# A change to a kernel

A Trainium2 kernel in Tile for eight cores. Each change is traced through the code before it is run; then its result is given, and at the end why.

## The inputs

From the reference program:

~~~python
D_MODEL = 2048
BATCH = 1
SEQ = 512
DEPTH = 1
N_BRANCH = 4
BRANCH_WIDTH = D_MODEL // 4
LRU_WIDTH = BRANCH_WIDTH
LRU_BLOCKS = 8
LRU_BLOCK_DIM = LRU_WIDTH // LRU_BLOCKS
LRU_CONV = 4
LRU_C = 8.0
POOL_WIDTH = BRANCH_WIDTH
POOL_WINDOWS = (2, 4, 8, 16)
POOL_GROUPS = 4
POOL_GROUP_DIM = POOL_WIDTH // POOL_GROUPS
SCONV_WIDTH = BRANCH_WIDTH
SCONV_K = 3
ATTN_HEADS = 8
HEAD_DIM = BRANCH_WIDTH // ATTN_HEADS
ATTN_WIDTH = ATTN_HEADS * HEAD_DIM
Q_BLOCK = 128
D_FF = 4 * D_MODEL
EPS = 1e-6
IN_SIZES = (LRU_WIDTH, POOL_WIDTH, 3 * SCONV_WIDTH, 3 * ATTN_WIDTH, ATTN_HEADS, N_BRANCH * D_MODEL)
N_IN = sum(IN_SIZES)
kernel_name = "hybrid_gated_parallel_mixers"
_drawn_inputs = setup_float32
def setup_float32(seed: int = 0) -> dict:
    key = jax.random.key(0)
    ks = jax.random.split(key, 24)
    L, D, W = DEPTH, D_MODEL, BRANCH_WIDTH
    nrm = lambda k, shape, fan: jax.random.normal(k, shape, jnp.float32) * (fan ** -0.5)
    u = jax.random.uniform(ks[9], (L, LRU_WIDTH), jnp.float32, 0.9, 0.999)
    a0 = u ** (1.0 / LRU_C)
    return {
        "x": jax.random.normal(ks[0], (BATCH, SEQ, D), jnp.float32),
        "norm_mix_g": 1.0 + 0.1 * jax.random.normal(ks[1], (L, D), jnp.float32),
        "w_in": nrm(ks[2], (L, D, N_IN), D),
        "lru_conv_w": nrm(ks[3], (L, LRU_CONV, LRU_WIDTH), LRU_CONV),
        "lru_conv_b": 0.02 * jax.random.normal(ks[4], (L, LRU_WIDTH), jnp.float32),
        "lru_wr": nrm(ks[5], (L, LRU_BLOCKS, LRU_BLOCK_DIM, LRU_BLOCK_DIM), LRU_BLOCK_DIM),
        "lru_br": 0.02 * jax.random.normal(ks[6], (L, LRU_WIDTH), jnp.float32),
        "lru_wi": nrm(ks[7], (L, LRU_BLOCKS, LRU_BLOCK_DIM, LRU_BLOCK_DIM), LRU_BLOCK_DIM),
        "lru_bi": 0.02 * jax.random.normal(ks[8], (L, LRU_WIDTH), jnp.float32),
        "lru_lambda": jnp.log(a0) - jnp.log1p(-a0),
        "pool_w": nrm(ks[10], (L, POOL_GROUPS, POOL_GROUP_DIM, POOL_GROUP_DIM), POOL_GROUP_DIM),
        "pool_scale": 1.0 + 0.1 * jax.random.normal(ks[11], (L, POOL_WIDTH), jnp.float32),
        "sconv_w": nrm(ks[12], (L, SCONV_K, SCONV_WIDTH), SCONV_K),
        "q_norm_g": 1.0 + 0.1 * jax.random.normal(ks[13], (L, HEAD_DIM), jnp.float32),
        "k_norm_g": 1.0 + 0.1 * jax.random.normal(ks[14], (L, HEAD_DIM), jnp.float32),
        "forget_b": jax.random.uniform(ks[15], (L, ATTN_HEADS), jnp.float32, 1.0, 5.0),
        "w_branch": nrm(ks[16], (L, N_BRANCH, W, D), W),
        "w_out": nrm(ks[17], (L, D, D), D),
        "norm_mlp_g": 1.0 + 0.1 * jax.random.normal(ks[18], (L, D), jnp.float32),
        "w_mlp_up": nrm(ks[19], (L, D, D_FF), D),
        "w_mlp_down": nrm(ks[20], (L, D_FF, D), D_FF),
    }
def setup_float32(seed=0):
    import zlib
    import numpy as np
    out = dict(_drawn_inputs(seed))
    spreads = {}
    factors = {'lru_br': 45.046, 'lru_bi': 31.647, 'q_norm_g': 4.929, 'k_norm_g': 5.051}
    for name, (base, spread) in spreads.items():
        noise = np.random.default_rng([zlib.crc32(name.encode()), seed]).standard_normal(out[name].shape)
        drawn = base * np.exp(spread * noise) if base else spread * noise
        out[name] = __import__('jax').numpy.asarray(drawn.astype(out[name].dtype))
    for name, factor in factors.items():
        out[name] = (out[name] * factor).astype(out[name].dtype)
    return out
def setup_inputs():
    return {k: jnp.asarray(v).astype(jnp.bfloat16) for k, v in setup_float32(0).items()}
~~~

## The kernel

This version passes the check below.

~~~python
import contextlib
import numpy as np
import ml_dtypes
from concourse import mybir
import concourse.bass as bass
BF = mybir.dt.bfloat16
F32 = mybir.dt.float32
AF = mybir.ActivationFunctionType
OP = mybir.AluOpType
AX = mybir.AxisListType
AXS = ("core_a", "core_b", "hbm")
GROUPS = [list(range(8))]
PAT = "R p f -> S p R f"
EPS = 1e-6
def input_shard_spec():
    return {
        "x": (None, None, AXS),
        "norm_mix_g": (None, AXS),
        "norm_mlp_g": (None, AXS),
        "lru_conv_w": (None, None, AXS),
        "lru_conv_b": (None, AXS),
        "lru_br": (None, AXS),
        "lru_bi": (None, AXS),
        "lru_lambda": (None, AXS),
        "lru_wr": (None, AXS, None, None),
        "lru_wi": (None, AXS, None, None),
        "sconv_w": (None, None, AXS),
        "forget_b": (None, AXS),
        "w_branch": (None, None, None, AXS),
        "w_out": (None, None, AXS),
        "w_mlp_up": (None, None, AXS),
        "w_mlp_down": (None, None, AXS),
    }
def _consts():
    p = np.arange(128)[:, None]
    j = np.arange(128)[None, :]
    ident = (p == j).astype(np.float32)
    one = np.ones((128, 2), np.float32)
    mask = np.where(j > p, -1e30, 0.0).astype(np.float32)
    halves = np.zeros((128, 2), np.float32)
    halves[0:64, 0] = 1.0
    halves[64:128, 1] = 1.0
    cst = np.concatenate([mask, halves, one], 1).astype(ml_dtypes.bfloat16)
    bands = []
    for w in (2, 4, 8, 16):
        inside = (j - p >= 0) & (j - p < w)
        d = inside / w - ident
        d0 = inside / np.minimum(j + 1, w) - ident
        prev = ((j + 128 - p) < w) / w
        bands.append(np.concatenate([d0, prev, 0 * d, 0 * d, d, prev], 1))
    band = np.concatenate(bands, 0).astype(ml_dtypes.bfloat16)
    return ident.astype(ml_dtypes.bfloat16), cst, band
def kernel(tc, ins, outs):
    nc = tc.nc
    V, A, T, S, G = nc.vector, nc.scalar, nc.tensor, nc.sync, nc.gpsimd
    out = outs[0]
    w_in = ins["w_in"]
    id_np, cst_np, band_np = _consts()
    id_d = nc.inline_tensor(id_np, name="id_np")
    cst_d = nc.inline_tensor(cst_np, name="cst_np")
    hot_d = nc.inline_tensor(np.eye(8, dtype=np.float32).astype(ml_dtypes.bfloat16), name="hot_np")
    band_d = nc.inline_tensor(band_np, name="band_np")
    pid = S.partition_id()
    st = contextlib.ExitStack()
    with st:
        st.enter_context(tc.manual_schedule())
        P = st.enter_context(tc.tile_pool(name="P", bufs=1, side="left"))
        PS = st.enter_context(tc.tile_pool(name="PS", bufs=1, space=bass.MemoryType.PSUM))
        e1 = contextlib.ExitStack()
        E1 = e1.enter_context(tc.tile_pool(name="E1", bufs=1, side="right"))
        e2 = contextlib.ExitStack()
        E2 = e2.enter_context(tc.tile_pool(name="E2", bufs=1, side="left"))
        def mm(name):
            return PS.tile([128, 512], F32, name=name, tag="mm", bufs=4)
        def sm(name):
            return PS.tile([128, 512], F32, name=name, tag="sm", bufs=3)
        SLOT = {"gW0": 0, "wA": 1, "wB": 2, "gW1": 3, "gW2": 4, "gW3": 5,
                "upW0": 0, "upW1": 1, "upW2": 2, "upW3": 3, "dW0": 4, "dW1": 5}
        def ring(name):
            return P.tile([128, 4096], BF, name=name, tag=f"w8{SLOT[name]}", bufs=1)
        cst = P.tile([128, 132], BF, name="cst")
        idt = P.tile([128, 128], BF, name="idt")
        ident = idt[:, :]
        ones1 = cst[:, 130:131]
        maskt = cst[:, 0:128]
        halves = cst[:, 128:130]
        gmix = P.tile([128, 2], BF, name="gmix")
        gmixf = P.tile([128, 2], F32, name="gmixf")
        prm = P.tile([128, 16], BF, name="prm")
        pf = P.tile([128, 16], F32, name="pf")
        prm2 = P.tile([128, 4], BF, name="prm2")
        pf2 = P.tile([128, 4], F32, name="pf2")
        px = P.tile([128, 8], F32, name="px")
        xTo = P.tile([128, 2, 512], BF, name="xTo")
        st1 = P.tile([128, 4], F32, name="st1")
        st1a = P.tile([128, 8, 4], F32, name="st1a")
        rs1 = P.tile([128, 4], F32, name="rs1")
        st2 = P.tile([128, 4], F32, name="st2")
        st2a = P.tile([128, 8, 4], F32, name="st2a")
        rs2 = P.tile([128, 4], F32, name="rs2")
        brW = P.tile([128, 2, 8, 256], BF, name="brW")
        woW = P.tile([128, 16, 256], BF, name="woW")
        mg = P.tile([128, 2, 512], BF, name="mg")
        x1 = P.tile([128, 2, 512], BF, name="x1")
        x1g = P.tile([128, 2, 512], BF, name="x1g")
        x1a = P.tile([128, 2, 8, 512], BF, name="x1a")
        x1n = P.tile([128, 4, 256], BF, name="x1n")
        xTa = E1.tile([128, 2, 8, 512], BF, name="xTa")
        ya = E1.tile([128, 2, 8, 512], BF, name="ya")
        mga = E1.tile([128, 2, 8, 512], BF, name="mga")
        wgs = E1.tile([128, 4, 192], BF, name="wgs")
        psl = E1.tile([128, 4], BF, name="psl")
        pslf = E1.tile([128, 4], F32, name="pslf")
        fp = E1.tile([128, 32], F32, name="fp")
        fpa = E1.tile([128, 8, 32], F32, name="fpa")
        tg = E1.tile([128, 2, 4, 512], BF, name="tg")
        xn = E2.tile([128, 4, 256], BF, name="xn", tag="xn")
        xg = E2.tile([128, 2, 512], BF, name="xg", tag="xg")
        wz = E2.tile([128, 512], BF, name="wz")
        gWv = lambda t: t[:].rearrange("p (j r c) -> p j r c", j=2, r=8)
        gW = [gWv(ring("gW0"))]
        wA = ring("wA")[:].rearrange("p (i k c) -> p i k c", i=2, k=16)
        wB = ring("wB")[:].rearrange("p (i k c) -> p i k c", i=2, k=16)
        wT = [wB[:, 0], wA[:, 0], wA[:, 1]]
        wBx = wB[:, 1].rearrange("p k c -> p (k c)")
        wbp = wBx[:, 0:1024].rearrange("p (g c) -> p g c", g=4)
        wg = wBx[:, 1024:1536].rearrange("p (g c) -> p g c", g=4)
        gW += [gWv(ring(f"gW{b}")) for b in range(1, 4)]
        wV = E2.tile([128, 16, 128], BF, name="wV")
        band = E2.tile([128, 768], BF, name="band")
        wf = E2.tile([128, 2, 8], BF, name="wf")
        hot = E2.tile([128, 8], BF, name="hot")
        wrp = E2.tile([128, 128], BF, name="wrp")
        V.memset(prm[:], 0.0)
        V.memset(prm2[:], 0.0)
        V.memset(wz[:], 0.0)
        xv = ins["x"][0].rearrange("(t p) d -> p t d", p=128)
        S.dma_start(out=xn[:], in_=xv)
        A.dma_start(out=idt[:], in_=id_d[:, :])
        col = lambda ap: ap.rearrange("o c -> c o")
        A.dma_start(out=gmix[:], in_=ins["norm_mix_g"][0].rearrange("(j p) -> p j", p=128))
        def gcols(b, j):
            src = w_in[0, :, bass.ds(pid * 256 + (4104 + b * 2048), 256)].rearrange("(r j p) c -> p r j c", j=2, p=128)
            return src[:, :, j, :]
        def wcols(c0, n=64):
            return w_in[0, :, bass.ds(pid * 64 + c0, n)].rearrange("(k p) c -> p k c", p=128)
        S.dma_start(out=gW[0][:, 0], in_=gcols(0, 0))
        S.dma_start(out=wf[:], in_=w_in[0, bass.ds(pid * 256, 256), 4096:4104].rearrange("(j p) c -> p j c", p=128))
        c1 = contextlib.ExitStack()
        cc1 = c1.enter_context(tc.collective(
            replica_groups=GROUPS,
            shared_outs=[xTa[:], ya[:], st1a[:], fpa[:], mga[:], x1a[:]], sems=12))
        sem_i = [0]
        def send(cc, dst, src):
            i = sem_i[0]
            sem_i[0] += 1
            n = cc.remote_dma_broadcast_einops(dst, src, remote_sem=cc.sems[i], repeat=PAT)
            cc.wait_inc(cc.sems[i], n, acquire=[dst])
        G.memset(wrp[:], 0.0)
        scr = mm("scr0")
        def dummy(n):
            for _ in range(n):
                T.matmul(scr[:], wz[:, 0:128], wz[:], start=True, stop=True)
        dummy(5)
        V.tensor_copy(gmixf[:], gmix[:])
        tp = []
        for j in range(2):
            t_ = PS.tile([128, 512], BF, name=f"xtp{j}", tag="sm", bufs=3)
            tp.append(t_)
            for t in range(4):
                T.transpose(t_[:, t * 128:(t + 1) * 128], xn[:, t, j * 128:(j + 1) * 128], ident)
            hv = [slice(0, 256), slice(256, 512)]
            if j == 0:
                for h in hv:
                    V.tensor_scalar(xg[:, j, h], t_[:, h], gmixf[:, j:j + 1], None, OP.mult)
                    send(cc1, xTa[:, 0, :, h], xg[:, 0, h])
                V.memset(gW[0][0:1, 1, 0, 0:1], 0.0)
                V.memset(gW[0][0:1, 1, 4, 0:1], 0.0)
                sqj = E2.tile([128, 256], BF, name="sqj")
                for t in range(4):
                    A.activation(sqj[:], xn[:, t, :], AF.Square, accum_out=st1[:, t:t + 1])
                send(cc1, st1a[:], st1[:])
            else:
                for h in hv:
                    A.activation(xg[:, j, h], t_[:, h], AF.Copy, scale=gmixf[:, j:j + 1])
                    send(cc1, xTa[:, 1, :, h], xg[:, 1, h])
                A.copy(wT[1][0:1, 0, 0:1], gmixf[0:1, 0:1])
        dummy(4)
        psfp = sm("psfp")
        for t in range(4):
            for j in range(2):
                T.matmul(psfp[:, t * 8:t * 8 + 8], xg[:, j, t * 128:(t + 1) * 128], wf[:, j, :], start=j == 0, stop=j == 1)
        V.tensor_copy(fp[:], psfp[:, 0:32])
        send(cc1, fpa[:], fp[:])
        for j in range(2):
            V.tensor_copy(xTo[:, j, :], tp[j][:])
        for q in range(2):
            S.dma_start(out=gW[0][:, 1, q * 4:(q + 1) * 4], in_=gcols(0, 1)[:, q * 4:(q + 1) * 4])
        wA5 = wT[1].rearrange("p (r j) c -> p r j c", j=2)
        for j in range(2):
            for ci, c0 in enumerate((0, 1536)):
                src = w_in[0, :, bass.ds(pid * 64 + c0, 64)].rearrange("(r j p) c -> p r j c", j=2, p=128)
                S.dma_start(out=wA5[:, :, j, ci * 64:(ci + 1) * 64], in_=src[:, :, j, :])
        S.dma_start(out=wT[2][:, :, 0:64], in_=wcols(2048))
        S.dma_start(out=wT[2][:, :, 64:128], in_=wcols(1024))
        S.dma_start(out=wV[:, :, 0:64], in_=wcols(3584))
        S.dma_start(out=wV[:, :, 64:128], in_=wcols(512))
        S.dma_start(out=hot[:], in_=hot_d[bass.ds(pid, 1), :].to_broadcast([128, 8]))
        S.dma_start(out=cst[:], in_=cst_d[:, :])
        S.dma_start(out=wrp[0:64, 0:64], in_=ins["lru_wr"][0, 0])
        S.dma_start(out=wrp[0:64, 64:128], in_=ins["lru_wi"][0, 0])
        S.dma_start(out=wT[0][:, :, 0:64], in_=wcols(2560))
        S.dma_start(out=wT[0][:, :, 64:128], in_=wcols(3072))
        S.dma_start(out=band[:], in_=band_d[bass.ds((pid // 2) * 128, 128), :])
        G.dma_start(out=prm[:, 15:16], in_=ins["forget_b"][0:1, 0:1].to_broadcast([128, 1]))
        G.dma_start(out=prm[0:64, 11:12], in_=col(ins["lru_lambda"][0:1, :]))
        G.dma_start(out=prm[0:64, 4:8], in_=ins["lru_conv_w"][0].rearrange("k c -> c k"))
        G.dma_start(out=prm[64:128, 5:8], in_=ins["sconv_w"][0].rearrange("k c -> c k"))
        G.dma_start(out=prm[0:64, 8:9], in_=col(ins["lru_conv_b"][0:1, :]))
        G.dma_start(out=prm[0:64, 9:10], in_=col(ins["lru_br"][0:1, :]))
        G.dma_start(out=prm[64:128, 9:10], in_=col(ins["lru_bi"][0:1, :]))
        for b in range(1, 4):
            for j in range(2):
                S.dma_start(out=gW[b][:, j], in_=gcols(b, j))
        BL, BU = (0, 3), (2, 1)
        for p_ in range(2):
            S.dma_start(out=brW[0:64, p_], in_=ins["w_branch"][0, BL[p_]].rearrange("(r q) c -> q r c", q=64))
            if p_ == 0:
                S.dma_start(out=brW[64:128, p_], in_=ins["w_branch"][0, BU[p_]].rearrange("(r q) c -> q r c", q=64))
            else:
                S.dma_start(out=wg, in_=ins["pool_w"][0].rearrange("g i j -> i g j"))
                S.dma_start(out=wbp, in_=ins["w_branch"][0, 1].rearrange("(g p) c -> p g c", p=128))
        S.dma_start(out=woW[:], in_=ins["w_out"][0].rearrange("(k p) c -> p k c", p=128))
        KT = [(R, j) for j in range(2) for R in range(8)]
        def proj(i, name):
            ps = mm(name)
            for n, (R, j) in enumerate(KT):
                T.matmul(ps[:], wT[i][:, R * 2 + j, :], xTa[:, j, R, :], start=n == 0, stop=n == 15)
            return ps
        g0 = [[mm(f"g0{h}{c}") for c in range(2)] for h in range(2)]
        def gate0(j, h):
            for c, R in [(c, R) for q in range(0, 8, 4) for c in range(2) for R in range(q, q + 4)]:
                    T.matmul(g0[h][c][:, 0:256], gW[0][:, j, R, c * 128:(c + 1) * 128], xTa[:, j, R, h * 256:(h + 1) * 256],
                             start=j == 0 and R == 0, stop=j == 1 and R == 7)
        gate0(0, 0)
        gate0(0, 1)
        V.tensor_reduce(rs1[:], st1a[:].rearrange("p r t -> p t r"), AX.X, OP.add)
        V.tensor_scalar(rs1[:], rs1[:], 1.0 / 2048, EPS, OP.mult, OP.add)
        A.activation(rs1[:], rs1[:], AF.Sqrt)
        V.reciprocal(rs1[:], rs1[:])
        rb = E2.tile([128, 2, 4, 128], BF, name="rb")
        rhi = P.tile([128, 4], BF, name="rhi")
        rlo = P.tile([128, 4], BF, name="rlo")
        def spread(dst, hi, lo, src, n=4):
            V.tensor_copy(hi[:], src)
            V.tensor_tensor(lo[:], src, hi[:], OP.subtract)
            for h, s_ in enumerate((hi, lo)):
                V.tensor_copy(dst[:, h].rearrange("p a (b c) -> p (a b) c", b=n // 4),
                              s_[:].unsqueeze(2).to_broadcast([128, n, 512 // n]))
        def rows(ps, sp, parts=2):
            for t in range(4):
                for h in range(parts):
                    T.matmul(ps[:, t * 128:(t + 1) * 128], sp[:, h, t, :], ident, start=h == 0, stop=h == parts - 1)
        V.tensor_copy(rhi[:], rs1[:])
        V.tensor_copy(rb[:, 0], rhi[:].unsqueeze(2).to_broadcast([128, 4, 128]))
        vpad = E2.tile([128, 4, 128], BF, name="vpad")
        zpad = E2.tile([128, 4, 128], BF, name="zpad")
        kh = E2.tile([128, 512], BF, name="kh")
        CX = E2.tile([128, 516], BF, name="CX")
        pw = P.tile([128, 8], F32, name="pw")
        G.memset(vpad[:], 0.0)
        G.memset(zpad[:], 0.0)
        G.memset(wgs[:], 0.0)
        G.memset(kh[:], 0.0)
        qh = E2.tile([128, 512], BF, name="qh")
        G.memset(qh[64:128, :], 0.0)
        G.memset(qh[64:65, :], 1.0)
        G.memset(qh[96:97, :], 1.0)
        G.memset(CX[:], 0.0)
        V.memset(pw[:], -0.5)
        G.dma_start(out=prm2[0:64, 0:1], in_=col(ins["q_norm_g"][0:1, :]))
        G.dma_start(out=prm2[64:128, 0:1], in_=col(ins["k_norm_g"][0:1, :]))
        G.dma_start(out=prm2[:, 2:4], in_=ins["norm_mlp_g"][0].rearrange("(j p) -> p j", p=128))
        G.dma_start(out=psl[:], in_=ins["pool_scale"][0].rearrange("(g p) -> p g", p=128))
        gate0(1, 0)
        psr = sm("psr")
        rows(psr, rb, 1)
        rsb = E1.tile([128, 512], F32, name="rsb")
        A.copy(rsb[:], psr[:])
        gate0(1, 1)
        z0 = []
        for h in range(2):
            z = E1.tile([128, 512], F32, name=f"z0{h}", tag="zt", bufs=2)
            z0.append(z)
            for c in range(2):
                V.tensor_tensor(z[:, c * 256:(c + 1) * 256], g0[h][c][:, 0:256], rsb[:, h * 256:(h + 1) * 256], OP.mult)
        ps2 = proj(1, "psT2")
        gcx = E2.tile([128, 512], BF, name="gcx")
        xcx = E2.tile([128, 512], BF, name="xcx")
        gbx = E2.tile([128, 512], BF, name="gbx")
        up_ = slice(64, 128)
        lo = slice(0, 64)
        V.tensor_tensor(CX[lo, 3:515], ps2[lo, :], rsb[lo, :], OP.mult)
        V.tensor_tensor(gcx[up_, :], ps2[up_, :], rsb[up_, :], OP.mult)
        V.tensor_copy(pf[:], prm[:])
        V.tensor_scalar(px[:, 0:1], pf[:, 15:16], -1.0, None, OP.mult)
        A.activation(px[:, 1:2], pf[:, 11:12], AF.Softplus, scale=-1.0)
        V.tensor_scalar(px[:, 2:3], pf[:, 9:10], 0.5, None, OP.mult)
        V.tensor_scalar(px[:, 1:2], px[:, 1:2], -4.0, None, OP.mult)
        ps3 = proj(2, "psT3")
        V.tensor_tensor(xcx[up_, :], ps3[lo, :], rsb[lo, :], OP.mult)
        V.tensor_tensor(CX[up_, 3:515], gcx[up_, :], xcx[up_, :], OP.mult)
        V.tensor_tensor(gbx[up_, :], ps3[up_, :], rsb[up_, :], OP.mult)
        psv = mm("psV").rearrange("p (t c) -> p t c", t=4)
        for t in range(4):
            for n, (R, j) in enumerate(KT):
                T.matmul(psv[:, t, :], xTa[:, j, R, t * 128:(t + 1) * 128], wV[:, R * 2 + j, :],
                         start=n == 0, stop=n == 15)
        Pm = [E2.tile([128, (Q + 1) * 128], BF, name=f"Pm{Q}") for Q in range(4)]
        sst = E2.tile([128, 12], F32, name="sst")
        def att_s(Q):
            n = (Q + 1) * 128
            ps = (mm if Q == 3 else sm)(f"psS{Q}")
            d, qs = Q * 128, qh[:, Q * 128:n]
            T.matmul(ps[:, 0:n], qs, kh[:, 0:n], start=True, stop=True)
            V.tensor_tensor(ps[:, d:n], ps[:, d:n], maskt, OP.add)
            V.tensor_reduce(sst[:, Q:Q + 1], ps[:, 0:n], AX.X, OP.max, negate=True)
            A.activation(Pm[Q][:], ps[:, 0:n], AF.Exp, bias=sst[:, Q:Q + 1], accum_out=sst[:, 4 + Q:5 + Q])
        def att_n(Q):
            V.reciprocal(sst[:, 8 + Q:9 + Q], sst[:, 4 + Q:5 + Q])
            V.tensor_scalar(Pm[Q][:], Pm[Q][:], sst[:, 8 + Q:9 + Q], None, OP.mult)
        PTa = E2.tile([128, 4, 512], BF, name="PTa")
        def att_t(Q):
            n = (Q + 1) * 128
            pt = PS.tile([128, 512], BF, name=f"psPT{Q}", tag="sm", bufs=3)
            for K in range(Q + 1):
                T.transpose(pt[:, K * 128:(K + 1) * 128], Pm[Q][:, K * 128:(K + 1) * 128], ident)
            A.copy(PTa[:, 0:Q + 1, Q * 128:n], pt[:, 0:n].rearrange("p (k q) -> p k q", q=128))
        yy = PS.tile([128, 512], F32, name="yy", tag="yy", bufs=1)
        def att_v():
            for K in range(3, -1, -1):
                T.matmul(yy[:, K * 128:512], vpad[:, K, :], PTa[:, K, K * 128:512],
                         start=False, stop=K == 0, skip_group_check=K > 0)
        def fold():
            pt = PS.tile([128, 512], BF, name="pswg", tag="sm", bufs=3)
            for g in range(4):
                T.transpose(pt[:, g * 128:(g + 1) * 128], wg[:, g, :], ident)
            for g in range(4):
                A.activation(wgs[:, g, 64:192], pt[:, g * 128:(g + 1) * 128], AF.Copy, scale=pslf[:, g:g + 1])
        def fold2(g):
            pw_ = sm(f"psf{g}")
            for r in range(2):
                T.matmul(pw_[:, r * 256:(r + 1) * 256], wgs[:, g, r * 64:r * 64 + 128], wbp[:, g, :], start=True, stop=True)
            (V.tensor_copy if g % 2 else A.copy)(brW[64:128, 1, 2 * g:2 * g + 2, :].rearrange("p r c -> p (r c)"), pw_[64:128, :])
        def pool_b():
            for s in range(4):
                n = (512, 256, 256, 128)[s]
                o = 0 if s == 0 else 512
                T.matmul(yy[:, s * 128:s * 128 + n], zpad[:, s, :], band[:, o:o + n],
                         start=s == 0, stop=False, skip_group_check=s > 0)
        ym = E2.tile([128, 2, 512], BF, name="ym", tag="xg")
        U = E2.tile([128, 512], F32, name="U")
        Ub = E2.tile([128, 512], BF, name="Ub")
        def conv(part):
            if part == 0:
                V.tensor_scalar(U[:], CX[:, 3:515], pf[:, 7:8], pf[:, 8:9], OP.mult, OP.add)
            for k in ((0,), (1, 2))[part]:
                V.scalar_tensor_tensor(U[:], CX[:, k:k + 512], pf[:, 4 + k:5 + k], U[:], OP.mult, OP.add)
            if part == 1:
                V.tensor_copy(Ub[:], U[:])
        L = lambda n: E2.tile([128, 512], F32, name=n)
        tr, aa, th, gi, a2 = L("tr"), L("aa"), L("th"), L("gi"), L("a2")
        def lru_g():
            pr = sm("psr_")
            T.matmul(pr[:], wrp[:], Ub[:], start=True, stop=True)
            A.activation(tr[:], pr[:], AF.Tanh, scale=0.5, bias=px[:, 2:3])
            A.activation(aa[lo, :], tr[lo, :], AF.Exp, scale=px[lo, 1:2], bias=px[lo, 1:2])
            A.activation(th[lo, :], tr[lo, :], AF.Tanh, scale=px[lo, 1:2], bias=px[lo, 1:2])
        def lru_m():
            A.activation(a2[lo, :], aa[lo, :], AF.Square)
            V.scalar_tensor_tensor(th[lo, :], a2[lo, :], 1.0, th[lo, :], OP.add, OP.mult)
            A.activation(th[lo, :], th[lo, :], AF.Sqrt, scale=-0.25)
        def lru_s():
            V.tensor_tensor(gi[lo, :], gi[lo, :], th[lo, :], OP.mult)
            V.tensor_tensor_scan(ym[lo, 0, :], aa[lo, :], gi[lo, :], 0.0, OP.mult, OP.add)
            V.tensor_tensor(ym[up_, 0, :], U[up_, :], gbx[up_, :], OP.mult)
            send(cc1, ya[:, 0], ym[:, 0, :])
        def y1():
            A.copy(ym[:, 1, :], yy[:])
            send(cc1, ya[:, 1], ym[:, 1, :])
        gps = {}
        def gate(h, b, c, mid=None):
            if c == 0:
                gps[0] = mm(f"psg{h}{b}").rearrange("p (c t) -> p c t", c=2)
            ps = gps[0]
            for n, (R, j) in enumerate(KT):
                T.matmul(ps[:, c, :], gW[b][:, j, R, c * 128:(c + 1) * 128],
                         xTa[:, j, R, h * 256:(h + 1) * 256], start=n == 0, stop=n == 15)
                if n == 8 and mid is not None:
                    mid()
        zt = {}
        def gate_z(h, b, split=False):
            z = E1.tile([128, 2, 256], F32, name=f"zt{h}{b}", tag="zt", bufs=2)
            zt[0] = z
            V.tensor_tensor(z[:], gps[0], rsb[:, h * 256:(h + 1) * 256].unsqueeze(1).to_broadcast([128, 2, 256]), OP.mult)
            if not split:
                gate_a(h, b)
        def gate_a(h, b):
            A.activation(tg[:, h, b, :], zt[0][:].rearrange("p c t -> p (c t)"), AF.Tanh, scale=0.5)
        conv(0)
        fl = E2.tile([128, 4], F32, name="fl")
        fall = E2.tile([128, 32], F32, name="fall")
        V.tensor_reduce(fall[:], fpa[:].rearrange("p r f -> p f r"), AX.X, OP.add)
        nl = E2.tile([128, 4], F32, name="nl")
        V.tensor_tensor(fall[:].rearrange("p (t h) -> p t h", h=8), fall[:].rearrange("p (t h) -> p t h", h=8),
                        hot[:].unsqueeze(1).to_broadcast([128, 4, 8]), OP.mult)
        V.tensor_reduce(fl[:], fall[:].rearrange("p (t h) -> p t h", h=8), AX.X, OP.add)
        V.tensor_tensor(fl[:], fl[:], rs1[:], OP.mult)
        A.activation(nl[:], fl[:], AF.Softplus, scale=-1.0, bias=px[:, 0:1])
        for t in range(4):
            A.activation(vpad[:, t, 0:64], psv[:, t, 0:64], AF.Copy, scale=rs1[:, t:t + 1])
            A.activation(zpad[:, t, 64:128], psv[:, t, 64:128], AF.Copy, scale=rs1[:, t:t + 1])
        for h in range(2):
            A.activation(tg[:, h, 0, :], z0[h][:], AF.Tanh, scale=0.5)
        conv(1)
        nlb = E2.tile([128, 2, 4, 128], BF, name="nlb", tag="xn")
        nhi = P.tile([128, 4], BF, name="nhi")
        nlo = P.tile([128, 4], BF, name="nlo")
        spread(nlb, nhi, nlo, nl[:])
        V.tensor_copy(pf2[:], prm2[:])
        V.tensor_copy(pslf[:], psl[:])
        V.tensor_copy(px[:, 4:5], pf2[:, 0:1])
        V.tensor_scalar(px[lo, 4:5], pf2[lo, 0:1], 0.125, None, OP.mult)
        ps1 = proj(0, "psT1")
        T1e = E2.tile([128, 512], BF, name="T1e")
        sqq = E2.tile([128, 512], BF, name="sqq")
        V.tensor_tensor(T1e[:], ps1[:], rsb[:], OP.mult)
        V.tensor_tensor(sqq[:], T1e[:], T1e[:], OP.mult)
        cum = E2.tile([128, 512], F32, name="cum")
        r64, r96 = slice(64, 65), slice(96, 97)
        psc = sm("psc")
        rows(psc, nlb)
        psn = sm("psn")
        def norms():
            for t in range(4):
                T.matmul(psn[:, t * 2:t * 2 + 2], sqq[:, t * 128:(t + 1) * 128], halves, start=True, stop=True)
            lru_g()
        gate(0, 1, 0, norms)
        rqk = E2.tile([128, 8], F32, name="rqk")
        V.tensor_scalar(rqk[:], psn[:, 0:8], 1.0 / 64, EPS, OP.mult, OP.add)
        G.tensor_tensor(rqk[:], rqk[:], pw[:], OP.pow)
        rqb = rb
        qhi = P.tile([128, 8], BF, name="qhi")
        qlo = P.tile([128, 8], BF, name="qlo")
        V.tensor_tensor_scan(cum[r64, :], qh[r64, :], psc[r64, :], 0.0, OP.mult, OP.add)
        G.tensor_copy(kh[r64, :], cum[r64, :])
        G.tensor_tensor(kh[r96, :], cum[r64, :], kh[r64, :], OP.subtract)
        V.scalar_tensor_tensor(gi[lo, :], tr[up_, :], 1.0, U[lo, :], OP.add, OP.mult)
        spread(rqb, qhi, qlo, rqk[:], 8)
        lru_m()
        gate(0, 1, 1)
        psx = sm("psx")
        rows(psx, rqb)
        V.scalar_tensor_tensor(qh[lo, :], T1e[lo, :], px[lo, 4:5], psx[lo, :], OP.mult, OP.mult)
        V.scalar_tensor_tensor(kh[lo, :], T1e[up_, :], px[up_, 4:5], psx[up_, :], OP.mult, OP.mult)
        gate_z(0, 1)
        gate(0, 2, 0)
        att_s(0)
        att_s(1)
        att_n(0)
        att_s(2)
        att_n(1)
        att_s(3)
        att_n(2)
        gate(0, 2, 1)
        att_n(3)
        pool_b()
        att_t(0)
        att_t(1)
        gate_z(0, 2, split=True)
        lru_s()
        gate(0, 3, 0)
        att_t(2)
        att_t(3)
        gate_a(0, 2)
        gate(0, 3, 1)
        gate_z(0, 3)
        att_v()
        y1()
        upW = [ring(f"upW{u}") for u in range(4)]
        A.copy(upW[1][0:1, 0:1], pf[0:1, 0:1])
        e2.close()
        M = st.enter_context(tc.tile_pool(name="M", bufs=1, side="left"))
        def load_up(u):
            S.dma_start(out=upW[u][:].rearrange("p (k c) -> p k c", c=256),
                        in_=ins["w_mlp_up"][0, :, u * 256:(u + 1) * 256].rearrange("(k p) c -> p k c", p=128))
        for u in range(2):
            load_up(u)
        W = P.tile([128, 2, 512], BF, name="Wp")
        def branch(h):
            m = []
            for p_ in range(2):
                pl = mm(f"pl{h}{p_}")
                pu = mm(f"pu{h}{p_}")
                for c in range(2):
                    for R in range(8):
                        T.matmul(pl[:, c * 256:(c + 1) * 256], brW[0:64, p_, R, c * 128:(c + 1) * 128],
                                 ya[0:64, p_, R, h * 256:(h + 1) * 256], start=R == 0, stop=R == 7)
                        T.matmul(pu[:, c * 256:(c + 1) * 256], brW[64:128, p_, R, c * 128:(c + 1) * 128],
                                 ya[64:128, p_, R, h * 256:(h + 1) * 256], start=R == 0, stop=R == 7)
                a, b = W[:, 0, :], W[:, 1, :]
                dst = mg[:, h, :]
                if p_ == 0:
                    V.scalar_tensor_tensor(dst, tg[:, h, BL[p_], :], 1.0, pl[:], OP.add, OP.mult)
                else:
                    V.scalar_tensor_tensor(b, tg[:, h, BL[p_], :], 1.0, pl[:], OP.add, OP.mult)
                    V.tensor_tensor(dst, dst, b, OP.add)
                V.scalar_tensor_tensor(a, tg[:, h, BU[p_], :], 1.0, pu[:], OP.add, OP.mult)
                V.tensor_tensor(dst, dst, a, OP.add)
            send(cc1, mga[:, h], mg[:, h, :])
        def wout(h):
            ps = mm(f"pw{h}").rearrange("p (c t) -> p c t", c=2)
            for ct in range(2):
                for n, (R, j) in enumerate(KT):
                    T.matmul(ps[:, ct, :], woW[:, R * 2 + j, ct * 128:(ct + 1) * 128],
                             mga[:, h, R, j * 256:(j + 1) * 256], start=n == 0, stop=n == 15)
            hs = slice(h * 256, (h + 1) * 256)
            V.scalar_tensor_tensor(x1[:, :, hs], ps, 0.5, xTo[:, :, hs], OP.mult, OP.add)
            for ct in range(2):
                V.tensor_scalar(x1g[:, h, ct * 256:(ct + 1) * 256], x1[:, ct, hs], pf2[:, 2 + ct:3 + ct], None, OP.mult)
            send(cc1, x1a[:, h], x1g[:, h, :])
        def wout_stat(h):
            for t in range(2):
                tt = h * 2 + t
                xp = PS.tile([128, 256], BF, name=f"xp{tt}", tag="sm", bufs=3)
                for ct in range(2):
                    T.transpose(xp[:, ct * 128:(ct + 1) * 128], x1[:, ct, tt * 128:(tt + 1) * 128], ident)
                A.activation(mg[:, 0, 0:256], xp[:], AF.Square, accum_out=st2[:, tt:tt + 1])
                A.copy(x1n[:, tt, :], xp[:])
        fold()
        gate(1, 1, 0)
        for g in range(4):
            fold2(g)
        A.copy(upW[2][0:1, 0:1], pf[0:1, 0:1])
        load_up(2)
        gate(1, 1, 1)
        gate_z(1, 1)
        branch(0)
        gate(1, 2, 0)
        gate(1, 2, 1)
        gate_z(1, 2)
        gate(1, 3, 0)
        V.tensor_copy(upW[3][0:1, 0:1], pf[0:1, 0:1])
        wout(0)
        load_up(3)
        gate(1, 3, 1)
        gate_z(1, 3)
        branch(1)
        wout_stat(0)
        late = {}
        def up(h, u):
            ps = mm(f"pup{h}{u}").rearrange("p (c t) -> p c t", c=2)
            for i in range(2):
                f = u * 2 + i
                for n, (R, j) in enumerate(KT):
                    T.matmul(ps[:, i, :], upW[u][:, (R * 2 + j) * 256 + i * 128:(R * 2 + j) * 256 + (i + 1) * 128],
                             x1a[:, h, R, j * 256:(j + 1) * 256], start=n == 0, stop=n == 15)
            rl = P.tile([128, 512], BF, name=f"rl{h}{u}", tag="rl", bufs=2)
            A.activation(rl[:], ps.rearrange("p c t -> p (c t)"), AF.Relu)
            o = late["hown"][:, h, u // 2, (u % 2) * 512:(u % 2 + 1) * 512]
            V.tensor_tensor(o, rl[:], rl[:], OP.mult)
        hown = M.tile([128, 2, 2, 1024], BF, name="hown")
        oo = M.tile([128, 4, 256], BF, name="oo")
        late["hown"] = hown
        up(0, 0)
        up(0, 1)
        wout(1)
        c1.close()
        e1.close()
        LT = st.enter_context(tc.tile_pool(name="LT", bufs=1, side="right"))
        ha = LT.tile([128, 2, 2, 8, 1024], BF, name="ha")
        og = LT.tile([128, 4, 8, 256], BF, name="og")
        dW = [(ring if q < 2 else lambda n: LT.tile([128, 4096], BF, name=n))(f"dW{q}")[:].rearrange("p (k c) -> p k c", c=256)
              for q in range(4)]
        cc2 = st.enter_context(tc.collective(
            replica_groups=GROUPS, shared_outs=[ha[:], og[:], st2a[:]], sems=11, stream="late"))
        sem_i[0] = 0
        send(cc2, ha[:, 0, 0], hown[:, 0, 0, :])
        for q in range(4):
            S.dma_start(out=dW[q], in_=ins["w_mlp_down"][0, q * 2048:(q + 1) * 2048, :].rearrange("(k p) c -> p k c", p=128))
        up(0, 2)
        wout_stat(1)
        send(cc2, st2a[:], st2[:])
        up(0, 3)
        send(cc2, ha[:, 0, 1], hown[:, 0, 1, :])
        V.tensor_reduce(rs2[:], st2a[:].rearrange("p r t -> p t r"), AX.X, OP.add)
        V.tensor_scalar(rs2[:], rs2[:], 1.0 / 2048, EPS, OP.mult, OP.add)
        V.reciprocal(rs2[:], rs2[:])
        up(1, 0)
        up(1, 1)
        send(cc2, ha[:, 1, 0], hown[:, 1, 0, :])
        up(1, 2)
        up(1, 3)
        send(cc2, ha[:, 1, 1], hown[:, 1, 1, :])
        for t in range(4):
            h, tt = t // 2, t % 2
            ps = mm(f"pd{t}")
            held = None
            cuts = (0, 128, 192, 256) if t == 3 else (0, 256)
            for c in range(len(cuts) - 1):
                cs = slice(cuts[c], cuts[c + 1])
                pc = ps[:, cs] if c == 0 else mm(f"pd3{c}")[:, cs]
                n = 0
                for ch in range(2):
                    for R in range(8):
                        for i in range(4):
                            T.matmul(pc, ha[:, h, ch, R, i * 256 + tt * 128:i * 256 + (tt + 1) * 128],
                                     dW[R // 2][:, R % 2 * 8 + ch * 4 + i, cs], start=n == 0, stop=n == 63)
                            n += 1
                if t == 3:
                    fin = V.scalar_tensor_tensor(oo[:, t, cs], pc, rs2[:, t:t + 1], x1n[:, t, cs], OP.mult, OP.add)
                    send(cc2, og[:, t, :, cs], oo[:, t, cs])
                    if held is not None:
                        held_st = S.dma_start(out=held[0], in_=held[1])
                        tc.add_manual_dep(held_st.ins, fin.ins.name, mybir.DependencyInfo(
                            mybir.DependencyClass.Sync, mybir.DependencyReason.DATA), reason="behind the last exchange")
                        held = None
                    ov = out[0, t * 128:(t + 1) * 128, :].rearrange("p (r c) -> p r c", r=8)[:, :, cs]
                    if c == 1:
                        held = (ov, og[:, t, :, cs])
                    else:
                        S.dma_start(out=ov, in_=og[:, t, :, cs])
            if t == 3:
                continue
            V.scalar_tensor_tensor(oo[:, t, :], ps[:, 0:256], rs2[:, t:t + 1], x1n[:, t, :], OP.mult, OP.add)
            send(cc2, og[:, t], oo[:, t, :])
            S.dma_start(out=out[0, t * 128:(t + 1) * 128, :], in_=og[:, t].rearrange("p r c -> p (r c)"))
~~~

## The check

Each version is built for the chip and then run in the instruction-level simulator with its race detector on. The run must end, and the outputs must be finite and agree with the reference within bounds. A version can fail by a data race, a semaphore race, a deadlock, NaN or inf, wrong values, a read of memory that it has not written, or a refusal by the build. The simulator fills memory that was never written with NaN and refuses most reads of bytes that still belong to an earlier tile. Tile gives a tile its slot at its first write; tiles of one tag take their slots in the order in which the code first writes them, while other ready work may be reordered; a deadlock over slots is found when the kernel is built. The race detector takes semaphore waits and drains, with what follows from them, as order. Queue order serves between TensorE's matmuls and transposes, except in the row-tile case below; on another engine it does not order a compute instruction's write after an earlier compute instruction's read, whatever the distance. It also counts as data races, when nothing orders them, two engines on one PSUM bank and 32-partition quadrant, reads included; two matmuls from different row tiles of one tiling mode into one bank and quadrant; and two Pool instructions in which different Q7 cores both read or both write the same 16 partitions, the cores being counted from each operand's start partition. A wait on an engine's compute instruction covers its earlier compute instructions. Most reads of SBUF or PSUM bytes last written under another tensor's name are refused, padding included.

## Change 1, to the kernel above

~~~diff
--- before.py
+++ after.py
@@ -135,17 +135,17 @@
         V.memset(prm2[:], 0.0)
         V.memset(wz[:], 0.0)
         xv = ins["x"][0].rearrange("(t p) d -> p t d", p=128)
-        S.dma_start(out=xn[:], in_=xv)
+        A.dma_start(out=xn[:, 0:2], in_=xv[:, 0:2])
         A.dma_start(out=idt[:], in_=id_d[:, :])
+        A.dma_start(out=xn[:, 2:4], in_=xv[:, 2:4])
         col = lambda ap: ap.rearrange("o c -> c o")
-        A.dma_start(out=gmix[:], in_=ins["norm_mix_g"][0].rearrange("(j p) -> p j", p=128))
+        G.dma_start(out=gmix[:], in_=ins["norm_mix_g"][0].rearrange("(j p) -> p j", p=128))
         def gcols(b, j):
             src = w_in[0, :, bass.ds(pid * 256 + (4104 + b * 2048), 256)].rearrange("(r j p) c -> p r j c", j=2, p=128)
             return src[:, :, j, :]
         def wcols(c0, n=64):
             return w_in[0, :, bass.ds(pid * 64 + c0, n)].rearrange("(k p) c -> p k c", p=128)
         S.dma_start(out=gW[0][:, 0], in_=gcols(0, 0))
-        S.dma_start(out=wf[:], in_=w_in[0, bass.ds(pid * 256, 256), 4096:4104].rearrange("(j p) c -> p j c", p=128))
         c1 = contextlib.ExitStack()
         cc1 = c1.enter_context(tc.collective(
             replica_groups=GROUPS,
@@ -184,16 +184,11 @@
                 for h in hv:
                     A.activation(xg[:, j, h], t_[:, h], AF.Copy, scale=gmixf[:, j:j + 1])
                     send(cc1, xTa[:, 1, :, h], xg[:, 1, h])
-                A.copy(wT[1][0:1, 0, 0:1], gmixf[0:1, 0:1])
         dummy(4)
-        psfp = sm("psfp")
-        for t in range(4):
-            for j in range(2):
-                T.matmul(psfp[:, t * 8:t * 8 + 8], xg[:, j, t * 128:(t + 1) * 128], wf[:, j, :], start=j == 0, stop=j == 1)
-        V.tensor_copy(fp[:], psfp[:, 0:32])
-        send(cc1, fpa[:], fp[:])
         for j in range(2):
             V.tensor_copy(xTo[:, j, :], tp[j][:])
+        V.tensor_copy(wT[1][0:1, 0, 0:1], gmixf[0:1, 0:1])
+        S.dma_start(out=wf[:], in_=w_in[0, bass.ds(pid * 256, 256), 4096:4104].rearrange("(j p) c -> p j c", p=128))
         for q in range(2):
             S.dma_start(out=gW[0][:, 1, q * 4:(q + 1) * 4], in_=gcols(0, 1)[:, q * 4:(q + 1) * 4])
         wA5 = wT[1].rearrange("p (r j) c -> p r j c", j=2)
@@ -238,11 +233,19 @@
                 T.matmul(ps[:], wT[i][:, R * 2 + j, :], xTa[:, j, R, :], start=n == 0, stop=n == 15)
             return ps
         g0 = [[mm(f"g0{h}{c}") for c in range(2)] for h in range(2)]
-        def gate0(j, h):
+        def gate0(j, h, mid=None):
             for c, R in [(c, R) for q in range(0, 8, 4) for c in range(2) for R in range(q, q + 4)]:
+                    if mid is not None and c == 0 and R == 4:
+                        mid()
                     T.matmul(g0[h][c][:, 0:256], gW[0][:, j, R, c * 128:(c + 1) * 128], xTa[:, j, R, h * 256:(h + 1) * 256],
                              start=j == 0 and R == 0, stop=j == 1 and R == 7)
         gate0(0, 0)
+        psfp = sm("psfp")
+        for t in range(4):
+            for j in range(2):
+                T.matmul(psfp[:, t * 8:t * 8 + 8], xg[:, j, t * 128:(t + 1) * 128], wf[:, j, :], start=j == 0, stop=j == 1)
+        V.tensor_copy(fp[:], psfp[:, 0:32])
+        send(cc1, fpa[:], fp[:])
         gate0(0, 1)
         V.tensor_reduce(rs1[:], st1a[:].rearrange("p r t -> p t r"), AX.X, OP.add)
         V.tensor_scalar(rs1[:], rs1[:], 1.0 / 2048, EPS, OP.mult, OP.add)
@@ -282,9 +285,8 @@
         G.dma_start(out=prm2[64:128, 0:1], in_=col(ins["k_norm_g"][0:1, :]))
         G.dma_start(out=prm2[:, 2:4], in_=ins["norm_mlp_g"][0].rearrange("(j p) -> p j", p=128))
         G.dma_start(out=psl[:], in_=ins["pool_scale"][0].rearrange("(g p) -> p g", p=128))
-        gate0(1, 0)
         psr = sm("psr")
-        rows(psr, rb, 1)
+        gate0(1, 0, lambda: rows(psr, rb, 1))
         rsb = E1.tile([128, 512], F32, name="rsb")
         A.copy(rsb[:], psr[:])
         gate0(1, 1)
@@ -539,12 +541,14 @@
                 A.copy(x1n[:, tt, :], xp[:])
         fold()
         gate(1, 1, 0)
-        for g in range(4):
-            fold2(g)
+        fold2(0)
+        fold2(1)
+        gate(1, 1, 1)
+        fold2(2)
+        fold2(3)
+        gate_z(1, 1)
         A.copy(upW[2][0:1, 0:1], pf[0:1, 0:1])
         load_up(2)
-        gate(1, 1, 1)
-        gate_z(1, 1)
         branch(0)
         gate(1, 2, 0)
         gate(1, 2, 1)
~~~

### Trace

1. Hunks in order.
 - (a) `xn` is loaded by two A-queue DMAs, `xn[:, 0:2]` and `xn[:, 2:4]`, with `idt` between them; it was one S DMA. `gmix` moves from the A queue to the G queue. The early `wf` DMA is removed.
 - (b) The guard write to `wT[1][0:1, 0, 0:1]` moves from A to V, after the `xTo` copies. The `psfp` block (T matmuls, `fp` copy, `send` to `fpa`) leaves this place. The `wf` DMA is re-added on S ahead of the `gW[0][:, 1]` loads.
 - (c) `gate0` gains `mid`. The `psfp` block now stands between `gate0(0, 0)` and `gate0(0, 1)`; tag `sm`, `cc1.sems`.
 - (d) `rows(psr, rb, 1)` is called from inside `gate0(1, 0)`.
 - (e) `fold2(0..1)`, `gate(1,1,1)`, `fold2(2..3)`, `gate_z`, then the `upW[2]` guard and `load_up(2)`; tags `sm`, `w82`.

2. Does the split `xn` load cover all that is read? `xn` is [128, 4, 256]; t = 0,1 and t = 2,3 together make four slabs, and `xv` has the same layout. Readers are `T.transpose(... xn[:, t, ...])` and the A Square. Each reads bytes under the name `xn` written by one of the two DMAs, and Tile puts waits on each. `nlb` later takes the tag `xn` slot after the same readers. Covered.

3. `gmix` on G: destination [128, 2], source dims (p, j) with j stepping 128, bf16 on both sides, so no cast. `prm2[:, 2:4]` has the same shape on the same queue, and the Trainium skill (DMA page) allows plain DMAs from GpSimd. Its reader `V.tensor_copy(gmixf[:], gmix[:])` follows in the code and waits on the DMA. The next G instruction, `G.memset(wrp[:], 0.0)`, touches other bytes.

4. The guard on `wT[1]`: `wT[1]` is `wA[:, 0]`, tag `w81`. V writes one bf16 element on partition 0 from `gmixf[0:1, 0:1]` (fp32, written by V earlier). The following S DMAs through `wA5` overwrite that element; the write-after-write edge is Tile's to wait on, now V to DMA. `wA` is the first tile of its slot, so nothing is released here. The element is legal for VectorE in SBUF.

5. `wf`: who writes it before the read? The S DMA precedes, in code, the moved `psfp` matmuls that read `wf[:, j, :]`. It depends on nothing but `pid`. After it on S, `gW[0][:, 1]` waits on two V memsets which V issues during j = 0. No wait on S points at a T instruction after `gate0(0, 0)`, so `wf` arrives.

6. `sm` slots, three buffers. First-write order before: xtp0, xtp1, psfp, psr. After: xtp0 slot 0, xtp1 slot 1, psfp slot 2 (first write after `gate0(0, 0)`), psr slot 0. psr needs xtp0 released: its last reader is `V.tensor_copy(xTo[:, 0, :], tp[0][:])`, earlier in V's order than the `fp` copy. psr's first write is inside `gate0(1, 0)`. The next, psS/psc-class tiles, follow unchanged. The order is the same as before and each release is upstream.

7. Is there a cycle across cores from the later `fp` send? T: `gate0(0, 0)` waits for `xTa[:, 0, :, 0:256]`, fed by each core's first `send`. Those depend on V `xg` writes, which precede everything moved. Then psfp runs, V copies `fp`, and the send goes out. V's next item, the `rs1` reduce, needs `st1a`, whose send depends on A Square only. Whichever engine carries the sends, the earlier items on it (the earlier sends, prm DMAs on G, weight loads on S) do not wait on `fpa`. The printed lines do not show which engine carries the wait of `wait_inc`; on any engine it needs only remote `fp` sends, which need only earlier `xTa` exchanges. No cycle.

8. Semaphore numbers. Sends in code order: xTa h0, h1 take 0, 1; st1a 2; xTa j=1 takes 3, 4; fpa 5; ya 6, 7; mga and x1a take 8 to 11. That is twelve for `sems=12`. fpa still gets index 5, on all cores alike, and each index is used once. No two increments share a wait.

9. `fpa` consumer: `V.tensor_reduce(fall[:], fpa...)` comes after `conv(0)`, far behind the send. `xg` readers now include later matmuls; `ym` shares tag `xg`, first written in `lru_s`/`y1`, and must wait for those T reads and the send reads. They precede it in the code.

10. `gate0` with `mid`. Trips for q=0: (0,0..3), (1,0..3); for q=4: (0,4) fires mid, (0,5..7), (1,4..7). The condition `c == 0 and R == 4` holds once. At that point g0[0][0] and g0[0][1] hold open accumulations in two `mm` banks, and `rows` starts groups in the psr bank. The Trainium skill's PSUM page limits a `first_mm` clear to its own 2 KiB bank, so the open sums survive. `rb[:, 0]` is written by V before, and `parts=1` reads only h = 0. rb rests on `st1a`, which does not depend on this gate. `A.copy(rsb[:], psr[:])` follows and reads a bank T no longer writes. All matmuls here use 128 rows, so row tiles do not differ. `mm` order: scr0 slot 0, g0 tiles slots 1, 2, 3, 0, unchanged.

11. The fold2 move. `psg11` bank: c = 0 group is complete before `gate(1, 1, 1)` starts c = 1, in disjoint columns; the clear leaves data. V reads it in `gate_z` only after both. `sm` order is pswg, psf0, psf1, psf2, psf3 as before; psf3 needs psf0 evacuated by A, issued already. V order fold2(1), fold2(3), gate_z has no dependence backwards. `gps[0]` is not changed by fold2.

12. Could `upW[2]` take slot `w82` while `wB` is read? `wbp` lies in `wB` and its last reader is the fold2(3) matmul. The guard `A.copy(upW[2][0:1, 0:1], ...)` now stands after fold2(3), and its slot wait is on T work already issued. If it had stayed above, A would block on a matmul whose psf slot needs A; the printed line is below, so that closes. `load_up(2)` follows it on S.

13. `brW[64:128, 1, ...]` slices 0..7 are all written by fold2(0..3) before `branch(0)` reads them. `upW[3]` on gW1's slot still comes after `gate(1, 1, 1)`.

14. Weighing: no fault met. The riskiest new access is the `upW[2]` guard against `wbp` reads in fold2(2) and fold2(3), closed by its place after `fold2(3)`; next is psfp's late `sm` slot, closed by unchanged first-write order. The forecast is a pass.

Verdict before the run: it passes the check (chance of passing: 90 in 100).

### Result

The version passed the check.

## Why change 1 passed

A near version read memory that it had not written, or went out of bounds:

~~~text
concourse.bass_interp.WorkerFailure: Worker process crashed during simulation: 1 (exit code 1), 2 (exit code 1), 3 (exit code 1), 4 (exit code 1), 5 (exit code 1), 7 (exit code 1), 8 (exit code 1)
Worker 1 raised RuntimeError: Attempt to read data for sbuf tensor wf_153 (id: 49) accessed memory that's uninitialized
(The other workers' errors are in this exception's `raised`, and on stderr.)
~~~

From that version to this one:

~~~diff
--- before.py
+++ after.py
@@ -186,10 +186,4 @@
                     send(cc1, xTa[:, 1, :, h], xg[:, 1, h])
         dummy(4)
-        psfp = sm("psfp")
-        for t in range(4):
-            for j in range(2):
-                T.matmul(psfp[:, t * 8:t * 8 + 8], xg[:, j, t * 128:(t + 1) * 128], wf[:, j, :], start=j == 0, stop=j == 1)
-        V.tensor_copy(fp[:], psfp[:, 0:32])
-        send(cc1, fpa[:], fp[:])
         for j in range(2):
             V.tensor_copy(xTo[:, j, :], tp[j][:])
@@ -247,4 +241,10 @@
                              start=j == 0 and R == 0, stop=j == 1 and R == 7)
         gate0(0, 0)
+        psfp = sm("psfp")
+        for t in range(4):
+            for j in range(2):
+                T.matmul(psfp[:, t * 8:t * 8 + 8], xg[:, j, t * 128:(t + 1) * 128], wf[:, j, :], start=j == 0, stop=j == 1)
+        V.tensor_copy(fp[:], psfp[:, 0:32])
+        send(cc1, fpa[:], fp[:])
         gate0(0, 1)
         V.tensor_reduce(rs1[:], st1a[:].rearrange("p r t -> p t r"), AX.X, OP.add)
~~~

The delicate place is `wf`. Change 1 moves its load behind the `wT[1]` guard, so the matmuls reading `wf[:, j, :]` must come later in the code than `S.dma_start(out=wf[:], ...)`. Tile derives its waits from the accesses in the order in which the code traces them: a read traced before the write gets no wait on it.

In the near version the load is already late, but the `psfp` matmuls still stand after `dummy(4)`, above the load. No earlier line writes `wf`, so the read meets unwritten bytes, and the message says so: `wf_153 ... uninitialized`. The two hunks move those lines, with the `fp` copy and the `send` to `fpa`, to just after `gate0(0, 0)`, below the load. Then the matmuls wait for the DMA. The kernel before change 1 was protected by loading `wf` early, beside `gW[0][:, 0]`.

The move costs nothing else. `psfp` is still the third tile of tag `sm`, ahead of `psr`. The `fpa` send is still the sixth, `cc1.sems[5]`, and its first reader, the `fall` reduce, comes after it. `wait_inc` only declares the count and holds no engine, so the later send cannot stall `gate0`. The last `upW[2]` risk is closed because its guard stands after `fold2(3)`, the last reader of `wbp`.

On a chip. No chip run of this version is shown, and a pass in the simulator leaves that open.

The trace in hindsight. The forecast was right. Step 5 decided it: "The S DMA precedes, in code, the moved `psfp` matmuls". The near version's message confirms that this order is what matters.

Step 5's sentence "No wait on S points at a T instruction after `gate0(0, 0)`" is too broad: `load_up(0)` on S waits for T's reads of `gW[0]`, whose slot `upW[0]` takes. That wait stands far behind the `wf` DMA on S, so the conclusion holds.

Step 12's remark that a guard left at its old place would block A on "a matmul whose psf slot needs A" does not show a cycle. `psf3` takes the slot of `psf0`, and A's copy of `psf0` in `fold2(0)` would stand ahead of that guard. The step's conclusion about the printed order holds.

Step 7 left open which engine carries the wait of `wait_inc`: by default none does, so that doubt is settled.

To carry over. When a load is moved later in a Tile kernel, check that every read of its tile also stands after it in the code, since a read traced before the write gets no wait on it and, if no earlier line writes the tile, meets unwritten memory.
